# A change to a kernel

A Trainium2 kernel in raw Bass. Each change is traced through the code before it is run; then its result is given, and at the end why.

## The inputs

From the reference program:

~~~python
D_MODEL = 1024
BATCH = 1
SEQ = 256
DEPTH = 1
HEAD_DIM = 64
DIL_GROUPS = ((128, 1), (512, 4), (2048, 16))
DIL_HEADS = 4
DIL_WIDTH = len(DIL_GROUPS) * DIL_HEADS * HEAD_DIM
DIL_OUT = DIL_HEADS * HEAD_DIM
SWA_Q_HEADS = 16
SWA_KV_HEADS = 2
SWA_REP = SWA_Q_HEADS // SWA_KV_HEADS
SWA_WINDOW = 128
SWA_Q_WIDTH = SWA_Q_HEADS * HEAD_DIM
SWA_KV_WIDTH = SWA_KV_HEADS * HEAD_DIM
N_ALIBI_HEADS = SWA_Q_HEADS + len(DIL_GROUPS) * DIL_HEADS
ATTN_BLOCK = 128
SPLIT_SIZES = (DIL_WIDTH, DIL_WIDTH, DIL_WIDTH, SWA_Q_WIDTH, SWA_KV_WIDTH, SWA_KV_WIDTH, D_MODEL, D_MODEL)
SPLIT_POINTS = tuple(sum(SPLIT_SIZES[:i + 1]) for i in range(len(SPLIT_SIZES) - 1))
IN_COLS = sum(SPLIT_SIZES)
N_EXPERTS = 32
TOP_K = 4
D_FF = 1024
SWIGLU_LIMIT = 7.0
SWIGLU_ALPHA = 1.702
MOE_BLOCK = 128
LN_EPS = 1e-5
DEEPNORM_ALPHA = (2 * DEPTH) ** 0.25
DEEPNORM_BETA = (8 * DEPTH) ** -0.25
NEG_INF = -1e30
DEPTH_2 = 2
GRID_W = 64
CTX_LEN = 256
N_MIXERS = 2
CHUNK = 128
A_HEADS = 8
def setup_inputs(seed=0):
    out = dict(first_inputs(seed))
    for name, value in second_inputs(seed + 1).items():
        if name != "x":
            out[name + "_2"] = value
    return out
def setup_inputs(seed=0):
    import zlib
    import numpy as np
    out = dict(_drawn_inputs(seed))
    spreads = {}
    factors = {'sinks': 4.695,
     'b_gate': 6.561,
     'b_up': 8.0,
     'b_down': 4.538,
     'ctx_2': 4.363,
     'c_ctx_2': 5.753,
     'b_mod_2': 4.662,
     'a_norm_g_2': 27.799,
     'a_norm_b_2': 30.034,
     'a_b_s_2': 35.668,
     'b_w_gate_2': 4.322,
     'b_gate_bias_2': 8.0,
     'b_gn_g_2': 64.0}
    for name, (base, spread) in spreads.items():
        noise = np.random.default_rng([zlib.crc32(name.encode()), seed]).standard_normal(out[name].shape)
        drawn = base * np.exp(spread * noise) if base else spread * noise
        out[name] = __import__('jax').numpy.asarray(drawn.astype(out[name].dtype))
    for name, factor in factors.items():
        out[name] = (out[name] * factor).astype(out[name].dtype)
    return out
~~~

## The kernel

This version passes the check below. Parts that the changes do not touch are left out, as marked.

~~~python
from contextlib import ExitStack
import numpy as np
import concourse.bass as bass
from concourse import mybir
F32 = mybir.dt.float32
U32 = mybir.dt.uint32
I32 = mybir.dt.int32
ALU = mybir.AluOpType
ACT = mybir.ActivationFunctionType
AX = mybir.AxisListType
P = 128
D = 1024
KT = D // P
T = 256
TT = T // P
HD = 64
# ... lines 17 to 19 left out
SLOPES = [float(np.float32(2.0 ** (-8.0 * (h + 1) / N_SLOPES))) for h in range(N_SLOPES)]
# ... lines 21 to 25 left out
NE, TOPK, SLOTS = 32, 4, 64
# ... lines 27 to 30 left out
PH, PK, NKEY = 8, 16, 128
GH, DK, DV, RANK, TAU = 4, 128, 256, 16, 16.0
CH = 64
LOWEST = -3.0e38
SLOT = KT * 512
NSLOT = 6
class Marks:
    def __init__(self, nc, ctx):
        self.nc, self.ctx, self.sems, self.n, self.spare = nc, ctx, {}, {}, []
# ... lines 40 to 47 left out
            def _(sp):
                for name in names:
                    sp.sem_clear(self.sems[name])
# ... lines 51 to 53 left out
    def up(self, ins, name, by=1):
        ins.then_inc(self(name), by)
        self.n[name] = self.n.get(name, 0) + by
        return self.n[name]
class Chain:
    def __init__(self, marks, eng, name):
        self.marks, self.eng, self.name = marks, eng, name
    def __call__(self, ins, name=None):
        name = name or self.name
        value = self.marks.up(ins, name)
        self.eng.wait_ge(self.marks(name), value)
class Banks:
    def __init__(self, marks):
        self.marks, self.used = marks, [0] * 8
    def plan(self, names, banks):
        table = {}
        for i, name in enumerate(names):
            bank = banks[i % len(banks)]
            table[name] = (bank, self.used[bank])
            self.used[bank] += 1
        return table
    def wait_free(self, pe, where):
        bank, nth = where
        if nth:
            pe.wait_ge(self.marks(f"bank_free{bank}"), nth)
    def fill(self, ins, where):
        ins.then_inc(self.marks(f"bank_full{where[0]}"), 1)
    def wait_full(self, eng, where):
        eng.wait_ge(self.marks(f"bank_full{where[0]}"), where[1] + 1)
    def free(self, ins, where):
        ins.then_inc(self.marks(f"bank_free{where[0]}"), 1)
    def free_chained(self, eng, ins, where):
        ins.then_inc(self.marks(f"bank_free{where[0]}"), 1)
        eng.wait_ge(self.marks(f"bank_free{where[0]}"), where[1] + 1)
class Ring:
    def __init__(self, marks, mem, chunks):
        self.marks, self.mem, self.chunks, self.sent = marks, mem, chunks, 0
        self.at = {}
        for n, (name, _, _) in enumerate(chunks):
            self.at.setdefault(name, n)
    def load(self, sp, end):
        for n in range(self.sent, min(end, len(self.chunks))):
            slot, nth = n % NSLOT, n // NSLOT
            _, src, size = self.chunks[n]
            if nth:
                sp.wait_ge(self.marks(f"chunk_used{slot}"), nth)
            sp.dma_start(self.mem[:, slot, 0:size], src).then_inc(self.marks(f"chunk_in{slot}"), 16)
        self.sent = max(self.sent, min(end, len(self.chunks)))
    def upto(self, name, count):
        return self.at[name] + count + NSLOT
    def wait(self, pe, name, i=0):
        n = self.at[name] + i
        pe.wait_ge(self.marks(f"chunk_in{n % NSLOT}"), 16 * (n // NSLOT + 1))
        return self.mem[:, n % NSLOT, :].rearrange("p (k j) -> p k j", k=KT)
    def used(self, ins, name, i=0):
        ins.then_inc(self.marks(f"chunk_used{(self.at[name] + i) % NSLOT}"), 1)
def products(nc, out, pairs):
    for i, (lhs, rhs) in enumerate(pairs):
        last = nc.tensor.matmul(out, lhs, rhs, start=i == 0, stop=i == len(pairs) - 1)
    return last
class Memory:
    def __init__(self, nc, ctx):
        def sb(name, shape, dtype=F32):
            return ctx.enter_context(nc.sbuf_tensor("sb_" + name, shape, dtype))
        self.ring = sb("ring", [P, NSLOT, SLOT])
        self.arena = sb("arena", [P, 16384])
# ... lines 120 to 127 stand in the diff
        self.act = sb("act", [P, PK])
        self.stats = sb("stats", [P, 64])
        self.count = sb("count", [1, 2], I32)
        self.norms, self.rows_sent = 0, 0
        self.ps = ctx.enter_context(nc.psum_tensor("ps", [P, 8, 512], F32))
    def const(self, name):
        a, n = CONST_AT[name]
        return self.consts[:, a:a + n]
    def part(self, start, *dims):
        size = int(np.prod(dims))
        flat = self.arena[:, start:start + size]
        names = "abcd"[:len(dims)]
        if len(dims) == 1:
            return flat
        return flat.rearrange(f"p ({' '.join(names)}) -> p {' '.join(names)}",
                              **{n: d for n, d in zip(names, dims)})
def constants():
    j, i = np.arange(P)[:, None], np.arange(P)[None, :]
    same = (j // CH) == (i // CH)
    parts = {
# ... lines 148 to 165 left out
    for block, (at, nk) in enumerate(((0, 128), (128, 256))):
# ... lines 167 to 172 left out
def attention(nc, d, m, M, banks, ring):
# ... lines 174 to 181 left out
    sc = rows[:, 2048:2048 + 2 * 772].rearrange("p (u c) -> p u c", u=2)
    spare = m.X[:, 2:4, :].rearrange("p a b -> p (a b)")
    dist = spare[:, 0:1536].rearrange("p (k c) -> p k c", k=4)
    sinks = spare[:, 1536:1552]
    X = m.X
# ... lines 187 to 197 left out
    with nc.Block() as block:
        @block.sync
        def _(sp):
            sp.dma_start(xT, d["xT"]).then_inc(M("xT_in"), 16)
            ring.load(sp, 2)
            sp.dma_start(m.consts[:, :], d["consts"]).then_inc(M("consts_in"), 16)
            sp.dma_start(dist, d["dist"]).then_inc(M("dist_in"), 16)
            sp.dma_start(sinks, d["sinks"].to_broadcast([P, 16])).then_inc(M("dist_in"), 16)
            sp.dma_start(X[:, 0:TT, :], d["x"].rearrange("(t p) c -> p t c", p=P)).then_inc(M("x_in"), 16)
            ring.load(sp, ring.upto("w_out", 2))
        @block.tensor
        def _(pe):
# ... lines 210 to 252 left out
            def scores(u):
# ... lines 254 to 258 left out
                for g in range(blocks(units[u])[0]):
                    if kind == "dil":
                        rows_ = slice((h % 2) * HD, (h % 2) * HD + HD)
                        qt, kt = Q_A + 2 * g + h // 2, K_A + 2 * g + h // 2
                    else:
                        rows_ = slice(g * HD, (g + 1) * HD)
# ... lines 265 to 274 left out
            for u, unit in enumerate(units):
# ... lines 276 to 293 left out
                for g in range(n_seg):
                    for kb in range(nb):
                        i = g * nb + kb
                        if kind == "dil":
                            rows_ = slice((h % 2) * HD, (h % 2) * HD + HD)
                            col, start, stop = g * 256 + h * HD, i == 0, i == n_seg * nb - 1
                        else:
                            rows_ = slice(g * HD, (g + 1) * HD)
# ... lines 302 to 324 left out
            for i in range(4):
                half, t = i // 2, i % 2
# ... lines 327 to 386 left out
        def _(dve):
            step = Chain(M, dve, "dve_step")
            dve.wait_ge(M("dist_in"), 32)
            def biased(u):
# ... lines 391 to 398 left out
                for g in range(n_seg):
                    if kind == "dil":
                        kindd, slope, col, src = 1 + g, SLOPES[16 + 4 * g + h], g * nk, g * nk
# ... lines 402 to 447 left out
            for i in range(KT):
                where = gm["m", i]
                banks.wait_full(dve, where)
                ins = nc.vector.tensor_tensor(tmp, m.ps[:, where[0], :].rearrange("p (a b) -> p a b", a=2), both[:, :, i, :], ALU.mult)
# ... lines 452 to 466 left out
def norm_dve(nc, dve, step, m, M, x, n, out=None):
# ... lines 468 to 484 left out
    for i, src in enumerate(sources):
# ... lines 486 to 497 left out
        self.top = m.part(4704, TT, 8)
        self.top_i = m.part(4720, TT, 8)
        self.top_at = m.arena[:, 4736:4744].bitcast(U32)
        self.exp = m.part(4752, 8)
        self.gatesT = m.part(4800, T)
        self.total = m.part(5056, NE + 2)
# ... lines 504 to 516 left out
        self.select = m.part(3072, SLOTS)
def route(nc, d, m, M, banks, ring):
# ... lines 519 to 523 left out
    with nc.Block() as block:
        @block.sync
        def _(sp):
            load_rows(sp, M, m, [d["lns"][i:i + 1, :] for i in range(4)])
            for dst, src in ((x.router, d["router_w"]), (x.router_b[0:1, :], d["router_b"]), (x.b_gate[0:NE, :], d["b_gate"]),
                             (x.b_up[0:NE, :], d["b_up"]), (x.b_down[0:NE, :], d["b_down"])):
                sp.dma_start(dst, src).then_inc(M("router_in"), 16)
            ring.load(sp, ring.at["moe"] + NSLOT)
# ... lines 532 to 581 left out
        def _(dve):
# ... lines 583 to 590 left out
            for t in range(TT):
# ... lines 592 to 594 left out
                top = x.top[:, t, :]
# ... lines 596 to 615 left out
            for t in range(TT):
                where = small["place", t]
                banks.wait_full(dve, where)
                ins = nc.vector.tensor_tensor(x.place[:, t, 0:NE], m.ps[:, where[0], 0:NE], x.chosen[:, t, :], ALU.mult)
# ... lines 620 to 629 left out
def moe(nc, d, m, M, banks, ring):
# ... lines 631 to 639 left out
    more = range(1, PASSES)
    def name(base, p):
        return base if p == 0 else base + "_more"
    def at(p, e, base=0):
# ... lines 644 to 650 left out
    def overflow(eng, body):
        count = eng.value_load(m.count[0:1, 0:1], min_val=0, max_val=T)
# ... lines 653 to 655 left out
    with nc.Block() as block:
# ... lines 657 to 778 left out
        def _(dve):
            step = Chain(M, dve, "dve_step")
            iota = m.const("iota")
# ... lines 782 to 787 left out
            def select(p, e):
                nc.vector.tensor_copy(x.select[0:NE, :], m.const("ident")[0:NE, bass.ds(e, 1)].to_broadcast([NE, SLOTS]))\
                    .then_inc(M(name("select_ready", p)), 1)
# ... lines 791 to 795 left out
            def one_pass(p):
# ... lines 797 to 807 left out
                with dve.Fori(0, NE) as e:
# ... lines 809 to 817 left out
                    nc.vector.tensor_tensor(x.g, x.g, x.sig, ALU.mult).then_inc(M(name("gs_ready", p)), 1)
# ... lines 819 to 828 left out
            for t in range(TT):
                X = m.X[:, t, :]
# ... lines 831 to 835 left out
SHIFT1, SCALE1, GATE1, SHIFT2, SCALE2, GATE2 = range(6)
def modulations(nc, d, m, M, banks, ring):
    bias = m.part(0, 2, 6 * D)
    c = m.H[:, 0, 0:KT * 2].rearrange("p (k s) -> p k s", k=KT)
    sc = m.H[:, 0, 16:16 + KT * 2].rearrange("p (k s) -> p k s", k=KT)
    stage = m.H[0:2, 1:4, :].rearrange("p a (b c) -> p (a b) c", b=2)
    n_stage = 6
    groups = [(layer, n) for layer in range(2) for n in range(12)]
    plan = banks.plan(groups, [0, 1, 2, 3])
    with nc.Block() as block:
        @block.sync
        def _(sp):
            sp.dma_start(c, d["c"]).then_inc(M("c_in"), 16)
            sp.dma_start(bias[0:1, :, :], d["b_mod"].rearrange("(o l) n -> o l n", o=1)).then_inc(M("c_in"), 16)
            sp.dma_start(m.X[:, 2:4, :], d["ctx"].rearrange("(t p) c -> p t c", p=P)).then_inc(M("ctx_in"), 16)
            for layer in range(2):
                for n in range(12):
# ... lines 853 to 855 left out
                    sp.dma_start(d["mod"][layer, :, n * 512:(n + 1) * 512], stage[:, i % n_stage, :]).then_inc(M(f"mod_out{i % n_stage}"), 16)
            for i in range(n_stage):
                sp.wait_ge(M(f"mod_out{i}"), 16 * (len(groups) // n_stage))
            sp.wait_ge(M("ctx_in"), 16)
        @block.tensor
        def _(pe):
            pe.wait_ge(M("c_in"), 32)
            pe.wait_ge(M("silu_c"), 1)
            for layer, n in groups:
                w = ring.wait(pe, "w_mod0", 12 * layer + n)
                where = plan[layer, n]
                banks.wait_free(pe, where)
                pairs = [(m.const("ones")[0:1, 0:2], bias[0:1, layer, n * 512:(n + 1) * 512])]
                pairs += [(sc[:, k, :], w[:, k, :]) for k in range(KT)]
# ... lines 870 to 879 stand in the diff
            nc.scalar.activation(sc, c, ACT.Silu).then_inc(M("silu_c"), 1)
            for i, (layer, n) in enumerate(groups):
                where = plan[layer, n]
                banks.wait_full(act, where)
                if i >= n_stage:
                    act.wait_ge(M(f"mod_out{i % n_stage}"), 16 * (i // n_stage))
                ins = nc.scalar.activation(stage[:, i % n_stage, :], m.ps[0:2, where[0], :], ACT.Copy,
                                           bias=1.0 if n // 2 in (SCALE1, SCALE2) else 0.0)
                banks.free_chained(act, ins, where)
                act.sem_inc(M("mod_staged"), 1)
def mod_row(d, layer, stream, which):
    return d["mod"][layer, stream:stream + 1, which * D:(which + 1) * D]
def modulate(nc, d, m, M, banks, ring, layer, scale, shift, tiles):
    hT = m.part(0, KT, tiles * P)
    plan = banks.plan([(t, n) for t in range(tiles) for n in range(2)], list(range(8)))
    base = M.n.get("h_ready_now", 0)
    with nc.Block() as block:
# ... lines 897 to 902 stand in the diff
            dve.wait_ge(M("rows_in"), m.rows_sent)
            for t in range(tiles):
                step(nc.vector.tensor_tensor(m.H[:, t, :], m.X[:, t, :], row(m, 2 * (t // 2)), ALU.mult))
                step(nc.vector.tensor_tensor(m.H[:, t, :], m.H[:, t, :], row(m, 2 * (t // 2) + 1), ALU.add), "h_ready_now")
        @block.tensor
        def _(pe):
            for t in range(tiles):
                pe.wait_ge(M("h_ready_now"), base + t + 1)
                for n in range(2):
                    where = plan[t, n]
                    banks.wait_free(pe, where)
                    for k in range(4):
                        last = nc.tensor.transpose(m.ps[:, where[0], k * P:(k + 1) * P],
                                                   m.H[:, t, (4 * n + k) * P:(4 * n + k + 1) * P], m.const("ident"))
                    banks.fill(last, where)
        @block.scalar
        def _(act):
            for t in range(tiles):
                for n in range(2):
                    where = plan[t, n]
                    banks.wait_full(act, where)
                    ins = nc.scalar.activation(hT[:, 4 * n:4 * n + 4, t * P:(t + 1) * P],
                                               m.ps[:, where[0], :].rearrange("p (k c) -> p k c", k=4), ACT.Copy)
                    banks.free(ins, where)
def residual(nc, d, m, M, banks, sums, layer, gate, which, tiles, out=None):
# ... lines 928 to 931 left out
    with nc.Block() as block:
        @block.sync
        def _(sp):
            load_rows(sp, M, m, [mod_row(d, layer, 0, gate), mod_row(d, layer, tiles // 2 - 1, gate),
                                 d["ln_g"][2 * layer + which:2 * layer + which + 1, :], d["ln_b"][2 * layer + which:2 * layer + which + 1, :]])
            if out is not None:
                view = out.rearrange("a (t p) c -> p (a t) c", p=P)
                for t in range(tiles):
                    sp.wait_ge(M("x_done"), base + t + 1)
                    sp.dma_start(view[:, t, :], m.X[:, t, :]).then_inc(M("stored"), 16)
                sp.wait_ge(M("stored"), 16 * tiles)
        @block.scalar
        def _(act):
            for t in range(tiles):
                norm_act(nc, act, m, M, n0 + t + 1)
        @block.vector
        def _(dve):
            step = Chain(M, dve, "dve_step")
            dve.wait_ge(M("rows_in"), m.rows_sent)
            for t in range(tiles):
                X = m.X[:, t, :]
                for n in range(2):
                    where = sums[t, n]
                    banks.wait_full(dve, where)
                    half = slice(n * 512, (n + 1) * 512)
                    ins = nc.vector.tensor_tensor(tmp[:, half], m.ps[:, where[0], :], row(m, t // 2)[:, half], ALU.mult)
# ... lines 958 to 962 left out
def chunk_mlp(nc, d, m, M, banks, ring):
    tiles = 4
# ... lines 965 to 972 left out
    z = banks.plan([(n, t) for n in range(4) for t in range(tiles)], list(range(8)))
    mixed = banks.plan([(t, n) for t in range(tiles) for n in range(2)], list(range(8)))
    turned = banks.plan([(t, n) for t in range(tiles) for n in range(2)], list(range(8)))
    sums = banks.plan([(t, n) for t in range(tiles) for n in range(2)], list(range(8)))
    with nc.Block() as block:
        @block.sync
        def _(sp):
# ... lines 980 to 986 stand in the diff
                w = ring.wait(pe, "a_w_in", n)
                for t in range(tiles):
                    where = z[n, t]
                    banks.wait_free(pe, where)
                    last = products(nc, m.ps[:, where[0], :], [(hT[:, k, t * P:(t + 1) * P], w[:, k, :]) for k in range(KT)])
                    banks.fill(last, where)
                pe.wait_ge(M(f"bank_full{where[0]}"), where[1] + 1)
                pe.sem_inc(M(f"chunk_used{(ring.at['a_w_in'] + n) % NSLOT}"), 1)
            pe.wait_ge(M("mlp_in"), 32)
            for t in range(tiles):
                pe.wait_ge(M("v_normed"), t + 1)
                for n in range(2):
                    where = mixed[t, n]
                    banks.wait_free(pe, where)
                    for k in range(4):
                        head = 4 * n + k
# ... lines 1003 to 1015 left out
            for n in range(2):
                w = ring.wait(pe, "a_w_out", n)
# ... lines 1018 to 1023 left out
                pe.sem_inc(M(f"chunk_used{(ring.at['a_w_out'] + n) % NSLOT}"), 1)
        @block.scalar
        def _(act):
            def gelu(n, t):
# ... lines 1028 to 1031 left out
                act.sem_inc(M("z_ready"), 1)
# ... lines 1033 to 1040 left out
            for t in range(tiles):
                for n in range(2):
# ... lines 1043 to 1047 left out
                    act.sem_inc(M("gatedT_ready"), 1)
        @block.vector
        def _(dve):
# ... lines 1051 to 1053 left out
            for t in range(tiles):
# ... lines 1055 to 1058 left out
                step(nc.vector.tensor_tensor(V, V, row(m, 1), ALU.add), "v_normed")
            for t in range(tiles):
                dve.wait_ge(M("z_ready"), 3 * tiles + t + 1)
                for n in range(2):
                    where = mixed[t, n]
                    banks.wait_full(dve, where)
                    half = slice(n * 512, (n + 1) * 512)
                    bias = b_s[:, 4 * n:4 * n + 4].rearrange("p (h c) -> p h c", c=1).to_broadcast([P, 4, P])
                    ins = nc.vector.tensor_tensor(tmp[:, half].rearrange("p (h c) -> p h c", h=4),
                                                  m.ps[:, where[0], :].rearrange("p (h c) -> p h c", h=4), bias, ALU.add)
# ... lines 1069 to 1101 stand in the diff
                if h % 4 == 0:
                    w = ring.wait(pe, f"w_q{layer}", h // 4)
                where = q["q", h]
                banks.wait_free(pe, where)
                j = h % 4
                last = products(nc, m.ps[:, where[0], 0:tok], [(w[:, k, j * P:(j + 1) * P], hT[:, k, :]) for k in range(KT)])
                banks.fill(last, where)
# ... lines 1109 to 1126 stand in the diff
                where = q["q", h]
# ... lines 1128 to 1192 stand in the diff
    v_buf = [m.part((BUFS + b) * D, D) for b in range(BUFS)]
    cur = [m.cur_idx[:, 0:PK], m.cur_idx[:, PK:2 * PK]]
    sums = banks.plan([(t, n) for t in range(tiles) for n in range(2)], list(range(2 * tiles)))
    pairs = PH // 2
    slots = PH * PK
    with nc.Block() as block:
        @block.gpsimd
        def _(pool):
            for t in range(tiles):
                with pool.Fori(0, pairs) as i:
                    for hh in range(2):
                        done = i * 2 * PK + ((first + t) * slots + hh * PK)
                        pool.wait_ge(M("idx_ready"), i * 2 + ((first + t) * PH + layer + hh + 1))
                        for lot in range(PK // LOT):
                            for table, bufs, free, arrived in ((d[f"u{layer}"], u_buf, "u_free", "u_in"),
                                                               (d[f"v{layer}"], v_buf, "v_free", "v_in")):
                                for j in range(LOT):
                                    k = lot * LOT + j
                                    b = k % BUFS
                                    pool.wait_ge(M(free), done + k + 1)
                                    pool.sem_inc(M("gather_ticket"), 1)
                                    pool.indirect_dma_start(bufs[b], None, table, bass.IndirectOffsetOnAxis(cur[hh][:, k:k + 1], 0))\
                                        .then_inc(M(f"{arrived}{b}"), 16)
        @block.vector
        def _(dve):
            def arrivals(t, i, hh, k):
# ... lines 1219 to 1228 stand in the diff
                            dve.wait_ge(M(f"u_in{b}"), arrivals(t, i, hh, k))
                            nc.vector.scalar_tensor_tensor(out=u_buf[b], in0=u_buf[b], scalar=1.0, in1=m.H[:, t, :], op0=ALU.mult,
                                                           op1=ALU.mult, accum_out=m.dots[:, k:k + 1]).then_inc(M("u_free"), 1)
                            if k % LOT == LOT - 1:
# ... lines 1233 to 1249 stand in the diff
                                act.wait_ge(M("u_free"), i * 2 * PK + (n + LOT + BUFS))
                                a = slice(k, k + LOT)
                                nc.scalar.activation(m.act[:, a], m.dots[:, a], ACT.Gelu_apprx_tanh).then_inc(M("gelu_done"), 1)
                                act.wait_ge(M("act_ready"), i * (2 * PK // LOT) + (n // LOT + 1))
                            act.wait_ge(M("v_free"), i * 2 * PK + (n - 3 + BUFS))
                            nc.scalar.activation(m.diag[k % 4], m.const("ident"), ACT.Copy, scale=m.act[:, k:k + 1]).then_inc(M("diag_ready"), 1)
        @block.tensor
        def _(pe):
            if first == 0:
                pe.sem_inc(M("v_free"), BUFS)
            for t in range(tiles):
                out = [m.ps[:, sums[t, n][0], :] for n in range(2)]
                for n in range(2):
                    banks.wait_free(pe, sums[t, n])
                    nc.tensor.matmul(out[n], m.const("zero"), m.H[:, t, 0:512], start=True, stop=False, skip_group_check=True)
                with pe.Fori(0, pairs) as i:
                    for hh in range(2):
                        for k in range(PK):
                            n_ = (first + t) * slots + hh * PK + k
                            b = k % BUFS
                            pe.wait_ge(M("diag_ready"), i * 2 * PK + (n_ + 1))
                            pe.wait_ge(M(f"v_in{b}"), i * (16 * 2 * PK // BUFS) + 16 * (n_ // BUFS + 1))
# ... lines 1272 to 1279 left out
def gla(nc, d, m, M, banks, ring):
    tiles = 4
# ... lines 1282 to 1289 left out
    H = m.H[:, :, :].rearrange("p a b -> p (a b)")
    qT = H[:, 0:1024].rearrange("p (h t) -> p h t", h=GH)
# ... lines 1292 to 1325 left out
    sums = banks.plan([(t, n) for t in range(TT) for n in range(2)], [0, 1, 2, 3])
    with nc.Block() as block:
        @block.sync
        def _(sp):
            sp.dma_start(w_gl, d["b_w_gl"]).then_inc(M("gla_in"), 16)
            sp.dma_start(w_gate[0:RANK + 1, :, :], d["b_w_gate"]).then_inc(M("gla_in"), 16)
            sp.dma_start(gn, d["b_gn_g"].to_broadcast([P, D])).then_inc(M("gla_in"), 16)
            ring.load(sp, ring.at["b_w_out"] + 2 + NSLOT)
        @block.tensor
        def _(pe):
# ... lines 1336 to 1355 left out
                    pe.sem_inc(M(f"chunk_used{(ring.at['b_w_in'] + chunk) % NSLOT}"), 1)
# ... lines 1357 to 1380 left out
                    banks.fill(nc.tensor.matmul(m.ps[:, where[0], :], m.const(("after", "before")[j]), g[:, t, j, :], start=True, stop=True), where)
# ... lines 1382 to 1390 left out
            def scores(h):
                where = atts["att", h]
                banks.wait_free(pe, where)
                for j in range(2):
                    for t in range(TT):
                        cols = slice(t * P, (t + 1) * P)
                        last = nc.tensor.matmul(m.ps[:, where[0], (j * TT + t) * P:(j * TT + t + 1) * P], k_in[:, j, h, cols],
                                                q_in[:, j, h, cols], start=True, stop=True)
                banks.fill(last, where)
# ... lines 1400 to 1402 left out
            for h in range(GH):
# ... lines 1404 to 1413 left out
                for s in range(8):
                    for j in range(2):
                        t, c = steps[j][s]
                        rows_ = slice(c * CH, (c + 1) * CH)
# ... lines 1418 to 1451 left out
        def _(act):
# ... lines 1453 to 1458 left out
            for job in jobs:
# ... lines 1460 to 1462 left out
                src = m.ps[:, where[0], :]
                func, scale = ACT.Copy, 1.0
# ... lines 1465 to 1470 left out
                else:
                    dst = (kT if kind == "kT" else qT)[:, 2 * i:2 * i + 2, :].rearrange("p a b -> p (a b)")
                    scale = 1.0 if kind == "kT" else DK ** -0.5
# ... lines 1474 to 1520 left out
        def _(dve):
# ... lines 1522 to 1524 left out
            for n, (t, j) in enumerate([(t, j) for t in range(tiles) for j in range(2)]):
# ... lines 1526 to 1530 left out
                ins = nc.vector.scalar_tensor_tensor(out=a, in0=z, scalar=-1.0, in1=low, op0=ALU.mult, op1=ALU.max)
# ... lines 1532 to 1545 left out
            def masked(h):
# ... lines 1547 to 1552 left out
                for j in range(2):
                    part = a[:, j * T:(j + 1) * T].rearrange("p (t i) -> p t i", t=TT)
                    mask = m.const(("fwd", "bwd")[j]).rearrange("p (o i) -> p o i", o=1).to_broadcast([P, TT, P])
                    ins = nc.vector.tensor_tensor(part, part, mask, ALU.mult)
# ... lines 1557 to 1561 left out
            for h in range(GH):
                if h + 1 < GH:
                    masked(h + 1)
                for s in range(7):
                    for j in range(2):
# ... lines 1567 to 1576 left out
                        else:
                            col = (j * GH + h) * 8 + 2 * t + c
                            ins = nc.vector.scalar_tensor_tensor(out=new, in0=S[:, j, (s - 1) % 2, :], scalar=decay[:, col:col + 1], in1=kv_,
                                                                 op0=ALU.mult, op1=ALU.add)
                        banks.free_chained(dve, ins, there)
                        dve.sem_inc(M(f"state_ready{j}"), 1)
# ... lines 1583 to 1594 left out
def program(nc, d, out):
    with ExitStack() as ctx:
        m = Memory(nc, ctx)
        d = dict(d, mod=nc.dram_tensor("mod_rows", [2, 2, 6 * D], F32, kind="Internal").ap())
        M = Marks(nc, ctx)
        banks = Banks(M)
# ... lines 1601 to 1605 left out
        for layer in range(2):
# ... lines 1607 to 1612 left out
        chunks += [("w_q1", d["w_q"][1, n], SLOT) for n in range(2)]
        ring = Ring(M, m.ring, chunks)
        attention(nc, d, m, M, banks, ring)
        route(nc,d,m,M,banks,ring)
        moe(nc,d,m,M,banks,ring)
        M.retire(LASTING)
        modulations(nc, d, m, M, banks, ring)
        modulate(nc, d, m, M, banks, ring, 0, SCALE1, SHIFT1, 4)
# ... lines 1621 to 1634 stand in the diff
    lead = w.shape[:-2]
    n = w.shape[-1] // 512
    w = w.reshape(*lead, KT, P, n, 512)
    k = len(lead)
    return np.ascontiguousarray(w.transpose(*range(k), k + 2, k + 1, k, k + 3)).reshape(*lead, n, P, KT * 512)
def pair_heads(w, axis):
    w = np.moveaxis(w, axis, -1)
    w = w.reshape(*w.shape[:-1], 2, SWA_PAIRS, HD).swapaxes(-3, -2).reshape(*w.shape[:-1], -1)
    return np.moveaxis(w, -1, axis)
# ... lines 1644 to 1702 left out
~~~

## The check

Each version is built for the chip and then run in the instruction-level simulator with its race detector on. The run must end, and the outputs must be finite and agree with the reference within bounds. A version can fail by a data race, a semaphore race, a deadlock, NaN or inf, wrong values, a read of memory that it has not written, or a refusal by the build. The simulator fills memory that was never written with NaN and refuses most reads of bytes that still belong to an earlier tile.

## Change 1, to the kernel above

~~~diff
--- before.py
+++ after.py
@@ -120,8 +120,8 @@
         self.H = sb("H", [P, 4, D])
         self.X = sb("X", [P, 4, D])
         self.consts = sb("consts", [P, CONST_COLS])
-        self.idx = sb("idx", [P, 4 * P + PK], U32)
-        self.wts = sb("wts", [P, 4 * P])
+        self.idx = sb("idx", [P, 2 * PK], U32)[:, :]
+        self.wts = sb("wts", [P, 4 * PK])
         self.diag = [sb(f"diag{i}", [P, P])[:, :] for i in range(4)]
         self.cur_idx = sb("cur_idx", [P, 2 * PK], U32)
         self.dots = sb("dots", [P, PK])
@@ -870,10 +870,6 @@
                 banks.fill(products(nc, m.ps[0:2, where[0], :], pairs), where)
                 pe.wait_ge(M(f"bank_full{where[0]}"), where[1] + 1)
                 pe.sem_inc(M(f"chunk_used{(ring.at['w_mod0'] + 12 * layer + n) % NSLOT}"), 1)
-        @block.vector
-        def _(dve):
-            nc.vector.memset(m.idx[:, :], 0).then_inc(M("idx_clear"), 1)
-            dve.wait_ge(M("idx_clear"), 1)
         @block.scalar
         def _(act):
             act.wait_ge(M("c_in"), 32)
@@ -897,6 +893,8 @@
         @block.sync
         def _(sp):
             load_rows(sp, M, m, [mod_row(d, layer, s, w) for s in range(tiles // 2) for w in (scale, shift)])
+            if (layer, scale) == (1, SCALE1):
+                ring.load(sp, ring.at["b_w_in"] + NSLOT)
         @block.vector
         def _(dve):
             step = Chain(M, dve, "dve_step")
@@ -980,7 +978,7 @@
             sp.dma_start(w_s, d["a_w_s"]).then_inc(M("mlp_in"), 16)
             sp.dma_start(b_s, d["a_b_s"]).then_inc(M("mlp_in"), 16)
             load_rows(sp, M, m, [d["a_norm"][i:i + 1, :] for i in range(2)])
-            ring.load(sp, ring.at["a_w_out"] + 2 + NSLOT)
+            ring.load(sp, ring.at["w_q0"] + 2 + NSLOT - FREE_SLOTS)
         @block.tensor
         def _(pe):
             for n in range(4):
@@ -1069,33 +1067,26 @@
                     banks.free_chained(dve, ins, where)
                 step(nc.vector.tensor_tensor(u[:, t, :], u[:, t, :], tmp, ALU.mult), "gated_ready")
     return sums
-def select(nc, d, m, M, banks, ring, layer, tiles):
+PAIRS = PH // 2
+SCORES = 4 * NKEY
+FREE_SLOTS = 3
+def pair_scores(m):
+    return m.ring[:, NSLOT - FREE_SLOTS:, :].rearrange("p a b -> p (a b)")
+def scores(nc, d, m, M, banks, ring, layer, tiles):
     tok = tiles * P
     hT = m.part(0, KT, tok)
     qT = m.part(4096, PH, tok)
-    s = m.part(8192, 16, NKEY)
-    rest = m.part(10240, 16, NKEY)
-    keys = m.part(12288, NKEY)
-    best = m.part(12416, 2, PH, PK)
-    best_at = m.arena[:, 12672:12928].bitcast(U32).rearrange("p (r k) -> p r k", r=16)
-    best_i = m.part(12928, 2, PH, PK)
-    sums = m.part(0, PH, PK, PK)
-    sums_rest = m.part(2048, PH, PK * PK)
-    top = m.part(13184, PH, PK)
-    top_at = m.arena[:, 13312:13440].bitcast(U32).rearrange("p (h k) -> p h k", h=PH)
-    part_at = m.arena[:, 13440:13568].bitcast(U32)
-    parts = m.part(13568, 2, P)
-    found = m.part(13824, 2, P)
-    hit = m.part(10240, P, PK)
-    z = m.part(14080, 2 * PH)
+    keys = m.part(8192, NKEY)
+    out = pair_scores(m)
     q = banks.plan([("q", h) for h in range(PH)], [0, 1, 2, 3])
-    sc = banks.plan([(t, p, i) for t in range(tiles) for p in range(2) for i in range(2)], [4, 5, 6, 7])
+    groups = [(t, p, i) for t in range(tiles) for i in range(2) for p in range(2)]
+    sc = banks.plan(groups, [4, 5, 6, 7])
     L = f"_{layer}"
     with nc.Block() as block:
         @block.sync
         def _(sp):
             sp.dma_start(keys, d["keys"][layer]).then_inc(M("keys_in"), 16)
-            ring.load(sp, ring.at[f"w_q{layer}"] + 2 + NSLOT)
+            ring.load(sp, ring.at[f"w_q{layer}"] + 2 + NSLOT - FREE_SLOTS)
         @block.tensor
         def _(pe):
             for h in range(PH):
@@ -1109,18 +1100,17 @@
                 if j == 3:
                     pe.wait_ge(M(f"bank_full{where[0]}"), where[1] + 1)
                     pe.sem_inc(M(f"chunk_used{(ring.at[f'w_q{layer}'] + h // 4) % NSLOT}"), 1)
-            pe.wait_ge(M("qT_ready" + L), PH)
             pe.wait_ge(M("keys_in"), 16 * (layer + 1))
-            for t in range(tiles):
-                for p in range(2):
-                    for i in range(2):
-                        where = sc[t, p, i]
-                        banks.wait_free(pe, where)
-                        rows_ = slice(p * HD, (p + 1) * HD)
-                        for k in range(4):
-                            last = nc.tensor.matmul(m.ps[:, where[0], k * P:(k + 1) * P], qT[rows_, 4 * i + k, t * P:(t + 1) * P],
-                                                    keys[rows_, :], start=True, stop=True)
-                        banks.fill(last, where)
+            for t, p, i in groups:
+                if t == 0:
+                    pe.wait_ge(M("qT_ready" + L), 4 * i + 4)
+                where = sc[t, p, i]
+                banks.wait_free(pe, where)
+                rows_ = slice(p * HD, (p + 1) * HD)
+                for k in range(4):
+                    last = nc.tensor.matmul(m.ps[:, where[0], k * P:(k + 1) * P], qT[rows_, 4 * i + k, t * P:(t + 1) * P],
+                                            keys[rows_, :], start=True, stop=True)
+                banks.fill(last, where)
         @block.scalar
         def _(act):
             for h in range(PH):
@@ -1128,65 +1118,111 @@
                 banks.wait_full(act, where)
                 banks.free_chained(act, nc.scalar.activation(qT[:, h, :], m.ps[:, where[0], 0:tok], ACT.Copy), where)
                 act.sem_inc(M("qT_ready" + L), 1)
-            for t in range(tiles):
-                if t:
-                    act.wait_ge(M("scores_sorted" + L), t)
-                for p in range(2):
-                    for i in range(2):
-                        where = sc[t, p, i]
-                        banks.wait_full(act, where)
-                        r = 8 * p + 4 * i
-                        ins = nc.scalar.activation(s[:, r:r + 4, :].rearrange("p a b -> p (a b)"), m.ps[:, where[0], :], ACT.Copy)
-                        banks.free_chained(act, ins, where)
-                        act.sem_inc(M("scores_out" + L), 1)
-                act.wait_ge(M("peer_top" + L), t + 1)
-                nc.scalar.activation(top, top, ACT.Exp).then_inc(M("peer_exp" + L), 1)
+            by_pair = out[:, 0:tiles * PAIRS * SCORES].rearrange("p (i a k) -> p i a k", a=2, k=SCORES // 2)
+            for t, p, i in groups:
+                where = sc[t, p, i]
+                banks.wait_full(act, where)
+                pair = t * PAIRS + 2 * i
+                banks.free(nc.scalar.activation(by_pair[:, pair:pair + 2, p, :], m.ps[:, where[0], :].rearrange("p (i k) -> p i k", i=2),
+                                                ACT.Copy), where)
         @block.vector
         def _(dve):
-            step = Chain(M, dve, "dve_step")
-            def each(make, rows_):
-                for r in range(rows_):
-                    value = M.up(make(r), "dve_step")
-                dve.wait_ge(M("dve_step"), value)
-            def top16(src, spare, values, places, rows_):
-                each(lambda r: nc.vector.max(values[:, r, 0:8], src[:, r, :]), rows_)
-                each(lambda r: nc.vector.max_index(places[:, r, 0:8], values[:, r, 0:8], src[:, r, :]), rows_)
-                each(lambda r: nc.vector.match_replace(out=spare[:, r, :], in_to_replace=values[:, r, 0:8], in_values=src[:, r, :],
-                                                       imm_value=LOWEST), rows_)
-                each(lambda r: nc.vector.max(values[:, r, 8:16], spare[:, r, :]), rows_)
-                each(lambda r: nc.vector.max_index(places[:, r, 8:16], values[:, r, 8:16], spare[:, r, :]), rows_)
-            iota = m.const("iota")[:, 0:PK].rearrange("p (o j) -> p o j", o=1)
-            best16 = best.rearrange("p a h k -> p (a h) k")
-            for t in range(tiles):
-                dve.wait_ge(M("scores_out" + L), 4 * (t + 1))
-                top16(s, rest, best16, best_at, 16)
-                dve.sem_inc(M("scores_sorted" + L), 1)
-                step(nc.vector.tensor_copy(best_i.rearrange("p a h k -> p (a h) k"), best_at))
-                first = best[:, 0, :, :].rearrange("p h (k o) -> p h k o", o=1).to_broadcast([P, PH, PK, PK])
-                second = best[:, 1, :, :].rearrange("p h (o k) -> p h o k", o=1).to_broadcast([P, PH, PK, PK])
-                step(nc.vector.tensor_tensor(sums, first, second, ALU.add))
-                top16(sums.rearrange("p h a b -> p h (a b)"), sums_rest, top, top_at, PH)
-                flat = top_at.rearrange("p h k -> p (h k)")
-                for n, (op, by) in enumerate(((ALU.logical_shift_right, 4), (ALU.bitwise_and, 15))):
-                    step(nc.vector.tensor_scalar(part_at, flat, by, None, op))
-                    step(nc.vector.tensor_copy(parts[:, n, :], part_at))
-                for n in range(2):
-                    at = parts[:, n, :].rearrange("p (r o) -> p r o", o=1).to_broadcast([P, P, PK])
-                    step(nc.vector.tensor_tensor(hit, at, iota.to_broadcast([P, P, PK]), ALU.is_equal))
-                    keys_i = best_i[:, n, :, :].rearrange("p h (o k) -> p h o k", o=1).to_broadcast([P, PH, PK, PK])
-                    hit4 = hit.rearrange("p (h k) j -> p h k j", h=PH)
-                    step(nc.vector.tensor_tensor(hit4, hit4, keys_i, ALU.mult))
-                    step(nc.vector.tensor_reduce(found[:, n, :], hit, axis=AX.X, op=ALU.add))
-                step(nc.vector.scalar_tensor_tensor(out=m.idx[:, t * P:(t + 1) * P], in0=found[:, 0, :], scalar=float(NKEY),
-                                                    in1=found[:, 1, :], op0=ALU.mult, op1=ALU.add))
-                step(nc.vector.tensor_copy(z[:, 0:PH], top[:, :, 0]))
-                z3 = z.rearrange("p (a h o) -> p a h o", a=2, o=1)
-                step(nc.vector.tensor_tensor(top, top, z3[:, 0, :, :].to_broadcast([P, PH, PK]), ALU.subtract), "peer_top" + L)
-                dve.wait_ge(M("peer_exp" + L), t + 1)
-                step(nc.vector.tensor_reduce(z[:, 0:PH], top, axis=AX.X, op=ALU.add))
-                step(nc.vector.reciprocal(z[:, PH:2 * PH], z[:, 0:PH]))
-                step(nc.vector.tensor_tensor(m.wts[:, t * P:(t + 1) * P].rearrange("p (h k) -> p h k", h=PH), top,
-                                             z3[:, 1, :, :].to_broadcast([P, PH, PK]), ALU.mult))
+            at = tiles * PAIRS * SCORES
+            dve.wait_ge(M("qT_ready" + L), PH)
+            nc.vector.memset(out[:, at:at + SCORES], 0.0).then_inc(M("list_ended"), 1)
+            dve.wait_ge(M("list_ended"), layer + 1)
+class Search:
+    def __init__(self, nc, dve, m, M, total):
+        self.nc, self.dve, self.m, self.M, self.n, self.total = nc, dve, m, M, 0, total
+        at = (4 * PAIRS + 1) * SCORES
+        def part(size):
+            nonlocal at
+            at += size
+            return pair_scores(m)[:, at - size:at]
+        self.s = part(SCORES).rearrange("p (r k) -> p r k", r=4)
+        self.rest = part(SCORES).rearrange("p (r k) -> p r k", r=4)
+        self.best = part(4 * PK).rearrange("p (r k) -> p r k", r=4)
+        self.best_at = part(4 * PK).bitcast(U32).rearrange("p (r k) -> p r k", r=4)
+        self.best_i = part(4 * PK).rearrange("p (r k) -> p r k", r=4)
+        self.sums = part(2 * PK * PK)
+        self.sums_rest = part(2 * PK * PK).rearrange("p (h k) -> p h k", h=2)
+        self.top = part(2 * PK).rearrange("p (h k) -> p h k", h=2)
+        self.top_at = part(2 * PK).bitcast(U32).rearrange("p (h k) -> p h k", h=2)
+        self.part_at = part(2 * PK).bitcast(U32)
+        self.parts = part(4 * PK).rearrange("p (n k) -> p n k", n=2)
+        self.found = part(4 * PK).rearrange("p (n k) -> p n k", n=2)
+        self.hit = part(2 * PK * PK)
+        self.z = part(4)
+    def each(self, instructions):
+        for ins in instructions:
+            ins.then_inc(self.M("search_step"), 1)
+            self.n += 1
+        self.dve.wait_ge(self.M("search_step"), self.total(self.n))
+    def stage(self, n, scores_at, exp_count):
+        v = self.nc.vector
+        s, rest, best, best_at, top, top_at = self.s, self.rest, self.best, self.best_at, self.top, self.top_at
+        sums = self.sums.rearrange("p (h k) -> p h k", h=2)
+        if n == 0:
+            self.each([v.tensor_copy(s.rearrange("p r k -> p (r k)"), pair_scores(self.m)[:, scores_at])])
+        elif n == 1:
+            self.each([v.max(best[:, r, 0:8], s[:, r, :]) for r in range(4)])
+        elif n == 2:
+            self.each([v.max_index(best_at[:, r, 0:8], best[:, r, 0:8], s[:, r, :]) for r in range(4)])
+        elif n == 3:
+            self.each([v.match_replace(out=rest[:, r, :], in_to_replace=best[:, r, 0:8], in_values=s[:, r, :], imm_value=LOWEST)
+                       for r in range(4)])
+        elif n == 4:
+            self.each([v.max(best[:, r, 8:16], rest[:, r, :]) for r in range(4)])
+        elif n == 5:
+            self.each([v.max_index(best_at[:, r, 8:16], best[:, r, 8:16], rest[:, r, :]) for r in range(4)])
+        elif n == 6:
+            four = best.rearrange("p (a h) k -> p a h k", a=2)
+            first = four[:, 0, :, :].rearrange("p h (k o) -> p h k o", o=1).to_broadcast([P, 2, PK, PK])
+            second = four[:, 1, :, :].rearrange("p h (o k) -> p h o k", o=1).to_broadcast([P, 2, PK, PK])
+            self.each([v.tensor_copy(self.best_i, best_at),
+                       v.tensor_tensor(self.sums.rearrange("p (h a b) -> p h a b", h=2, a=PK), first, second, ALU.add)])
+        elif n == 7:
+            self.each([v.max(top[:, h, 0:8], sums[:, h, :]) for h in range(2)])
+        elif n == 8:
+            self.each([v.max_index(top_at[:, h, 0:8], top[:, h, 0:8], sums[:, h, :]) for h in range(2)])
+        elif n == 9:
+            self.each([v.match_replace(out=self.sums_rest[:, h, :], in_to_replace=top[:, h, 0:8], in_values=sums[:, h, :],
+                                       imm_value=LOWEST) for h in range(2)])
+        elif n == 10:
+            self.each([v.max(top[:, h, 8:16], self.sums_rest[:, h, :]) for h in range(2)])
+        elif n == 11:
+            self.each([v.max_index(top_at[:, h, 8:16], top[:, h, 8:16], self.sums_rest[:, h, :]) for h in range(2)])
+        elif n in (12, 13):
+            op, by = ((ALU.logical_shift_right, 4), (ALU.bitwise_and, 15))[n - 12]
+            self.each([v.tensor_scalar(self.part_at, top_at.rearrange("p h k -> p (h k)"), by, None, op)])
+            self.each([v.tensor_copy(self.parts[:, n - 12, :], self.part_at)])
+        elif n in (14, 15):
+            half, rows_ = n - 14, 2 * PK
+            at = self.parts[:, half, :].rearrange("p (r o) -> p r o", o=1).to_broadcast([P, rows_, PK])
+            hit = self.hit.rearrange("p (r j) -> p r j", j=PK)
+            iota = self.m.const("iota")[:, 0:PK].rearrange("p (o j) -> p o j", o=1)
+            self.each([v.tensor_tensor(hit, at, iota.to_broadcast([P, rows_, PK]), ALU.is_equal)])
+            keys_i = self.best_i[:, 2 * half:2 * half + 2, :].rearrange("p h (o k) -> p h o k", o=1).to_broadcast([P, 2, PK, PK])
+            hit4 = self.hit.rearrange("p (h k j) -> p h k j", h=2, j=PK)
+            self.each([v.tensor_tensor(hit4, hit4, keys_i, ALU.mult)])
+            self.each([v.tensor_reduce(self.found[:, half, :], hit, axis=AX.X, op=ALU.add)])
+        elif n == 16:
+            z3 = self.z.rearrange("p (a h o) -> p a h o", a=2, o=1)
+            self.each([v.tensor_copy(self.z[:, 0:2], top[:, :, 0])])
+            v.tensor_tensor(top, top, z3[:, 0, :, :].to_broadcast([P, 2, PK]), ALU.subtract).then_inc(self.M("peer_top"), 1)
+        elif n == 17:
+            self.dve.wait_ge(self.M("peer_exp"), exp_count)
+            self.each([v.tensor_reduce(self.z[:, 0:2], top, axis=AX.X, op=ALU.add)])
+            self.each([v.reciprocal(self.z[:, 2:4], self.z[:, 0:2])])
+        elif n == 18:
+            z3 = self.z.rearrange("p (a h o) -> p a h o", a=2, o=1)
+            self.each([v.tensor_tensor(self.m.wts[:, 2 * PK:4 * PK].rearrange("p (h k) -> p h k", h=2), top,
+                                       z3[:, 1, :, :].to_broadcast([P, 2, PK]), ALU.mult)])
+        elif n == 19:
+            self.each([v.scalar_tensor_tensor(out=self.m.idx, in0=self.found[:, 0, :], scalar=float(NKEY), in1=self.found[:, 1, :],
+                                              op0=ALU.mult, op1=ALU.add)])
+SEARCH_END = 19
+SEARCH_STEPS = 1 + 4 * 5 + 2 + 2 * 5 + 4 + 6 + 1 + 2 + 1 + 1
 BUFS, LOT = 8, 4
 def peer(nc, d, m, M, banks, layer, tiles, first):
     u_buf = [m.part(b * D, D) for b in range(BUFS)]
@@ -1219,10 +1255,19 @@
                 return 16 * (((first + t) * slots + hh * PK + k) // BUFS + 1) + i * (16 * 2 * PK // BUFS)
             if first == 0:
                 dve.sem_inc(M("u_free"), BUFS)
+            searched = first * PAIRS + layer
+            head = Search(nc, dve, m, M, lambda n: searched * SEARCH_STEPS + n)
+            for n in range(SEARCH_END + 1):
+                head.stage(n, slice(0, SCORES), searched + 1)
+            nc.vector.tensor_copy(m.wts[:, 0:2 * PK], m.wts[:, 2 * PK:4 * PK]).then_inc(M("wts_moved"), 1)
+            nc.vector.tensor_copy(cur[0], m.idx[:, 0:PK]).then_inc(M("idx_ready"), 1)
+            dve.wait_ge(M("wts_moved"), searched + 1)
             for t in range(tiles):
-                if t == 0:
-                    nc.vector.tensor_copy(cur[0], m.idx[:, t * P:t * P + PK]).then_inc(M("idx_ready"), 1)
                 with dve.Fori(0, pairs) as i:
+                    done = searched + t * PAIRS + 1
+                    following = Search(nc, dve, m, M, lambda n: i * SEARCH_STEPS + (done * SEARCH_STEPS + n))
+                    def stage(n):
+                        following.stage(n, bass.ds(i * SCORES + (t * PAIRS + 1) * SCORES, SCORES), i + (done + 1))
                     for hh in range(2):
                         for k in range(PK):
                             b = k % BUFS
@@ -1233,17 +1278,31 @@
                                 lots = ((first + t) * slots + hh * PK + k) // LOT + i * (2 * PK // LOT)
                                 dve.wait_ge(M("gelu_done"), lots + 1)
                                 a = m.act[:, k + 1 - LOT:k + 1]
-                                nc.vector.tensor_tensor(a, a, m.wts[:, bass.ds(i * 2 * PK + (t * P + hh * PK + k + 1 - LOT), LOT)], ALU.mult)\
+                                nc.vector.tensor_tensor(a, a, m.wts[:, hh * PK + k + 1 - LOT:hh * PK + k + 1], ALU.mult)\
                                     .then_inc(M("act_ready"), 1)
+                            if hh == 0:
+                                stage(k)
+                            elif k < LOT:
+                                stage(PK + k)
                             if k == LOT - 1:
                                 dve.wait_ge(M("v_free"), i * 2 * PK + ((first + t) * slots + hh * PK + BUFS))
-                                nc.vector.tensor_copy(cur[1 - hh], m.idx[:, bass.ds(i * 2 * PK + (t * P + (hh + 1) * PK), PK)])\
-                                    .then_inc(M("idx_ready"), 1)
+                                nc.vector.tensor_copy(cur[1 - hh], m.idx[:, (1 - hh) * PK:(2 - hh) * PK]).then_inc(M("idx_ready"), 1)
+                    dve.wait_ge(M("act_ready"), i * (2 * PK // LOT) + ((first + t + 1) * slots // LOT - (pairs - 1) * 2 * PK // LOT))
+                    nc.vector.tensor_copy(m.wts[:, 0:2 * PK], m.wts[:, 2 * PK:4 * PK]).then_inc(M("wts_moved"), 1)
+                    dve.wait_ge(M("wts_moved"), i + (done + 1))
         @block.scalar
         def _(act):
+            searched = first * PAIRS + layer
+            top = Search(nc, None, m, M, None).top
+            def search_exp(count):
+                act.wait_ge(M("peer_top"), count)
+                nc.scalar.activation(top, top, ACT.Exp).then_inc(M("peer_exp"), 1)
+            search_exp(searched + 1)
             for t in range(tiles):
                 with act.Fori(0, pairs) as i:
                     for hh in range(2):
+                        if hh == 1:
+                            search_exp(i + (searched + t * PAIRS + 2))
                         for k in range(PK):
                             n = (first + t) * slots + hh * PK + k
                             if k % LOT == 0:
@@ -1621,14 +1680,14 @@
         sums = chunk_mlp(nc, d, m, M, banks, ring)
         residual(nc, d, m, M, banks, sums, 0, GATE1, 0, 4)
         modulate(nc, d, m, M, banks, ring, 0, SCALE2, SHIFT2, 4)
-        select(nc, d, m, M, banks, ring, 0, 4)
+        scores(nc, d, m, M, banks, ring, 0, 4)
         sums = peer(nc, d, m, M, banks, 0, 4, 0)
         residual(nc, d, m, M, banks, sums, 0, GATE2, 1, 4)
         modulate(nc, d, m, M, banks, ring, 1, SCALE1, SHIFT1, 4)
         sums = gla(nc, d, m, M, banks, ring)
         residual(nc, d, m, M, banks, sums, 1, GATE1, 0, 2)
         modulate(nc, d, m, M, banks, ring, 1, SCALE2, SHIFT2, 2)
-        select(nc, d, m, M, banks, ring, 1, 2)
+        scores(nc, d, m, M, banks, ring, 1, 2)
         sums = peer(nc, d, m, M, banks, 1, 2, 4)
         residual(nc, d, m, M, banks, sums, 1, GATE2, 1, 2, out)
 def chunked(w):
~~~

### Trace

1. Hunks in order.
   - Memory: `idx` goes from 528 to 32 columns and becomes an AP; `wts` goes from 512 to 64.
   - `modulations`: the `idx` memset and its `idx_clear` wait go.
   - `modulate`: the (1, SCALE1) call loads ring chunks up to `b_w_in`+6.
   - `chunk_mlp`: the prefetch ends at `w_q0`+5.
   - `select` becomes `scores`: the arena holds hT, qT, keys; banks 4-7 go by ACT into ring slots 3-5; a zero list end is set; `list_ended` is new.
   - `Search`: scratch in ring slots 3-5; `search_step`, `peer_top`, `peer_exp`.
   - `peer`: the DVE runs a head search and one search per pair; `wts_moved`; ACT does the Exp.
   - `program`: two calls renamed.

2. Space inside the three slots. They hold 3*4096 = 12288 columns. `at` starts at 17*512 = 8704. s and rest end at 9728, best/best_at/best_i at 9920, sums and sums_rest at 10944, top/top_at/part_at at 11040, parts and found at 11168, hit at 11680, z at 11684. This fits. The zero list of layer 0 is 8192:8704, below the scratch; in layer 1 it is 4096:4608.

3. Does a weight chunk share those slots? In layer 0, `w_q0`+5, +6, +7 are held back, so the last six loaded chunks are `w_q0`-1 to `w_q0`+4. The free slots are those of `w_q0`-1, `w_q0`, `w_q0`+1. They are slots 3, 4, 5 only if `w_q0` has index 4 modulo 6. The chunk list (lines 1601 to 1612) is left out. The printed parts that can be counted fit: 24 modulation chunks plus 4 `a_w_in` plus 2 `a_w_out` make 30, a multiple of 6, but the start is unseen. Nothing printed contradicts the index; this stays a risk. In layer 1 `w_q1` ends the list, so nothing follows it in any slot.

4. Is `w_q` still being read when the slots are overwritten? PE issues all eight q products before any score matmul and waits on `bank_full` at h=3 and h=7. ACT writes `by_pair` only after a score bank is full. The memset follows `dve.wait_ge(M("qT_ready" + L), PH)`, raised only after ACT read all eight products. Closed by those waits.

5. Are the held-back chunks ever loaded? `modulate` of layer 1 loads to `ring.at["b_w_in"] + NSLOT`. If `b_w_in` follows `w_q0`'s two chunks, that is +5, +6, +7. Their `chunk_used` predecessors were released in `chunk_mlp` and `scores`. The last search steps are waited by the DVE, and ACT's Exp is waited through `peer_exp`, before the block ends. In `chunk_mlp`, +4 needs the release of `a_w_out` 0, which that block gives. No wait is starved.

6. Score layout. A bank holds heads 4i..4i+3, 128 columns each. `"p (i k) -> p i k", i=2` gives two pairs of 256, sent to pairs t*4+2i and the next, half p. At t=3, i=1 these are pairs 14 and 15, columns 7168 to 8191. In `s` the row is 2*p + head, so `"p (a h) k", a=2` takes the halves correctly, and `best_i[:, 2*half:2*half+2]` agrees. `qT` is ready for the group: i=0 waits 4, i=1 waits 8. Consecutive groups alternate row halves but use different banks 4-7, and PE reuses a bank only after `wait_free`; a row-tile collision in one bank, which the Trainium skill's PSUM page warns of, does not arise.

7. Step counts. Stage 0 gives 1, stages 1-5 give 20, stage 6 gives 2, 7-11 give 10, 12-13 give 4, 14-15 give 6, 16 gives 1, 17 gives 2, 18 and 19 give 1 each: 48. `SEARCH_STEPS` is 1+20+2+10+4+6+1+2+1+1 = 48. Layer 0 makes 1+16 = 17 searches; layer 1 has `searched` = 4*4+1 = 17. Middle trip t=1, i=2: done = 5, base 7*48, after head plus six searches. It agrees.

8. Same-engine hazards. The VectorE page of the Trainium skill says DRAIN does not make a same-engine read after write safe. Each dependent stage waits in `each`. Stage 16's subtraction only raises `peer_top`; ACT waits for it, and stage 17 waits `peer_exp`. Exp counts: head 1; t=0, i=0 gives done+1 = 2 on the DVE and searched+2 = 2 on ACT; t=3, i=3 gives 17 on both.

9. Could `m.idx` be overwritten too early? Stages 0-15 run at hh=0. The copy into `cur[1]` at hh=0, k=3 reads columns 16:32 of the current pair. Stage 19 writes at hh=1, k=3, after `u_in` waits for gathers that needed that copy's `idx_ready`. Then `cur[0]` takes columns 0:16 of the next pair, after the `v_free` wait that shows all hh=0 gathers consumed. `idx_ready` is 1 from the prologue plus 2 per pair; after layer 0 it is 33, and Pool in layer 1 first waits 4*8+1+0+1 = 34, given by that prologue. Closed.

10. `wts`. Stage 18 fills 32:64 at hh=1, k=2 while products read 0:32. The move waits `act_ready`: at t=0, i=0 the value is 32-24 = 8, the eight lots of that pair; at t=3, i=3 it is 24+104 = 128. The move is waited by `wts_moved`: prologue 1, then 2, ending at 17; layer 1 begins at 18. The next pair reads after that wait.

11. Can ACT and the DVE lock? ACT at hh=1 waits `peer_top`, which the DVE raises at hh=1, k=0. That needs `u_in` of the first hh=1 row. Pool first issues v gathers k=12..15 of hh=0, needing PE to have consumed up to eight rows, whose diagonals ACT issued before `search_exp`. Pool's u gather for hh=1, k=0 needs nine u rows consumed; the DVE has done sixteen. `idx_ready` for hh=1 came at hh=0, k=3. The DVE waits `peer_exp` only at k=1, and its next `gelu_done` wait is at k=3, after ACT is released. No cycle.

12. The last search reads zeros at i=3 of the last tile: 3*512+(12+1)*512 = 8192, written by the memset. Ties yield finite values, and the resulting `cur[0]` is never gathered. Every `idx` and `wts` column read is written by stages 18 and 19 or the move, so removing the memset leaves no unwritten read. The dynamic slice ends at 8704 of 12288.

13. Operands. The new vector forms keep the removed code's dtypes, with fewer rows; all are SBUF and start at partition 0. The ACT copy reads one PSUM bank and writes fp32 SBUF. The arena in `scores` ends at 8320. The global `scores` is shadowed only inside `attention` and `gla`, which define their own.

14. No fault is found. The riskiest new access is the scores in ring slots 3-5 beside prefetched weights. It is closed on the release side by `2 + NSLOT - FREE_SLOTS`, with the slot index resting on the unseen chunk list. Second is the `idx` rewrite at stage 19, closed by the hh=1 `u_in` waits. The forecast is that the version passes.

Verdict before the run: it passes the check (chance of passing: 81 in 100).

### Result

The version passed the check.

## Why change 1 passed

A near version failed with a data race:

~~~text
PsumBankConflict: PSUM bank conflict (core 0): PE WRITE(ps) and the earlier PE WRITE(ps) both use PSUM bank 4, partitions 0-31, and nothing orders them: the earlier instruction is PE instruction #3831 and engine PE is only synchronized with PE instructions through #3829. PSUM collision: two Tensor Engine matmuls from different row tiles (stationary operands at SBUF partitions 0 and 64, tiling mode 64x128) write the same PSUM bank quadrant (partitions 0-127 and 0-127) without ordering. The PE array runs different row tiles of one tiling mode concurrently; on trn2 this is NRT error 1004 (PSUM_COLLISION) at 4 or more fp32 columns per matmul and silently wrong sums at 1-2 columns.
[cut]
~~~

From that version to this one:

~~~diff
--- before.py
+++ after.py
@@ -1080,5 +1080,6 @@
     out = pair_scores(m)
     q = banks.plan([("q", h) for h in range(PH)], [0, 1, 2, 3])
-    sc = banks.plan([(t, i) for t in range(tiles) for i in range(PAIRS)], [4, 5, 6, 7])
+    groups = [(t, p, i) for t in range(tiles) for i in range(2) for p in range(2)]
+    sc = banks.plan(groups, [4, 5, 6, 7])
     L = f"_{layer}"
     with nc.Block() as block:
@@ -1101,17 +1102,14 @@
                     pe.sem_inc(M(f"chunk_used{(ring.at[f'w_q{layer}'] + h // 4) % NSLOT}"), 1)
             pe.wait_ge(M("keys_in"), 16 * (layer + 1))
-            for t in range(tiles):
-                for i in range(PAIRS):
-                    if t == 0:
-                        pe.wait_ge(M("qT_ready" + L), 2 * i + 2)
-                    where = sc[t, i]
-                    banks.wait_free(pe, where)
-                    for p in range(2):
-                        rows_ = slice(p * HD, (p + 1) * HD)
-                        for hh in range(2):
-                            c = (2 * p + hh) * NKEY
-                            last = nc.tensor.matmul(m.ps[:, where[0], c:c + NKEY], qT[rows_, 2 * i + hh, t * P:(t + 1) * P],
-                                                    keys[rows_, :], start=True, stop=True)
-                    banks.fill(last, where)
+            for t, p, i in groups:
+                if t == 0:
+                    pe.wait_ge(M("qT_ready" + L), 4 * i + 4)
+                where = sc[t, p, i]
+                banks.wait_free(pe, where)
+                rows_ = slice(p * HD, (p + 1) * HD)
+                for k in range(4):
+                    last = nc.tensor.matmul(m.ps[:, where[0], k * P:(k + 1) * P], qT[rows_, 4 * i + k, t * P:(t + 1) * P],
+                                            keys[rows_, :], start=True, stop=True)
+                banks.fill(last, where)
         @block.scalar
         def _(act):
@@ -1121,10 +1119,11 @@
                 banks.free_chained(act, nc.scalar.activation(qT[:, h, :], m.ps[:, where[0], 0:tok], ACT.Copy), where)
                 act.sem_inc(M("qT_ready" + L), 1)
-            for t in range(tiles):
-                for i in range(PAIRS):
-                    where = sc[t, i]
-                    banks.wait_full(act, where)
-                    at = (t * PAIRS + i) * SCORES
-                    banks.free(nc.scalar.activation(out[:, at:at + SCORES], m.ps[:, where[0], :], ACT.Copy), where)
+            by_pair = out[:, 0:tiles * PAIRS * SCORES].rearrange("p (i a k) -> p i a k", a=2, k=SCORES // 2)
+            for t, p, i in groups:
+                where = sc[t, p, i]
+                banks.wait_full(act, where)
+                pair = t * PAIRS + 2 * i
+                banks.free(nc.scalar.activation(by_pair[:, pair:pair + 2, p, :], m.ps[:, where[0], :].rearrange("p (i k) -> p i k", i=2),
+                                                ACT.Copy), where)
         @block.vector
         def _(dve):
~~~

The riskiest place is the score matmuls. Operands `qT[rows_, ...]` and `keys[rows_, :]` start at SBUF partition 0 for p=0 and 64 for p=1, so the two halves are different row tiles.

In the passing version `where = sc[t, p, i]` gives each (p, i) its own bank: the groups (i0 p0), (i0 p1), (i1 p0), (i1 p1) take banks 4, 5, 6, 7. All four matmuls of a bank share one row half. The bank is reused only after `banks.wait_free(pe, where)`, which follows ACT's read.

The near version planned `(t, i)` and ran `for p in range(2)` inside one `where`. Rows 0 and then rows 64 wrote columns of one bank with no wait between. The message names this: bank 4, stationary operands at partitions 0 and 64, unordered. The rule stands in both the message and the Trainium skill's PSUM page: different row tiles of one tiling mode may not write one bank quadrant at the same time, disjoint columns included.

The passing version then has ACT restore the pair order through `by_pair[:, pair:pair + 2, p, :]`. That matches the `"p (a h) k"` split in the search.

On a chip. No chip run of this version is shown, and a pass in the simulator leaves that open.

The trace in hindsight. The forecast was right. Step 6 decided it: it gave each half its own bank and named `wait_free`. Recounted: 48 steps per search, 17 searches in layer 0, `idx_ready` 33 against a first layer 1 wait of 34, `act_ready` 8 and 128, scratch end 11684, last slice at 8192. Steps 3 and 5 rest on the left-out chunk list; the pass settles, for the simulator, that slots 3 to 5 are free when used. Step 14 ranked that first and the row tiles not at all, though the near run broke there.

To carry over. When matmuls of one tiling mode are regrouped so that one PSUM bank quadrant collects several products, check that all of them take their operands from the same row tile, or that a wait or an explicit drain stands between the tiles; disjoint columns do not help.
